# A change to a kernel

A Trainium2 kernel in raw Bass. Each change is traced through the code before it is run; then its result is given, and at the end why.

## The inputs

From the reference program:

~~~python
D_MODEL = 1024
BATCH = 1
SEQ = 256
DEPTH = 1
N_META = 16
GDN_HEADS = 8
GDN_DK = 128
GDN_DV = 128
CONV_WIDTH = 4
CHUNK = 64
ATT_HEADS = 8
ATT_KV_HEADS = 2
ATT_HD = 128
ATT_GROUP = ATT_HEADS // ATT_KV_HEADS
IDX_HEADS = 8
IDX_HD = 64
TOPK_MAX = 256
Q_BLOCK = 128
ROPE_THETA = 10000.0
D_FF = 4 * D_MODEL
EPS = 1e-6
GDN_QK_W = GDN_HEADS * GDN_DK
GDN_V_W = GDN_HEADS * GDN_DV
ATT_Q_W = ATT_HEADS * ATT_HD
ATT_KV_W = ATT_KV_HEADS * ATT_HD
SPLITS = (GDN_QK_W, GDN_QK_W, GDN_V_W, GDN_V_W, GDN_HEADS, GDN_HEADS,
          ATT_Q_W, ATT_KV_W, ATT_KV_W, IDX_HEADS * IDX_HD, IDX_HD, IDX_HEADS,
          D_MODEL, D_MODEL)
N_IN = sum(SPLITS)
DEPTH_2 = 2
N_A_LAYERS = DEPTH_2 // 2
N_B_LAYERS = DEPTH_2 - N_A_LAYERS
RET_HEADS = 4
RET_QK_DIM = D_MODEL // RET_HEADS
RET_V_DIM = 2 * RET_QK_DIM
RET_CHUNK = 128
DIFF_HEAD_DIM = 64
DIFF_HEADS = D_MODEL // (2 * DIFF_HEAD_DIM)
D_FF_2 = ((8 * D_MODEL // 3 + 127) // 128) * 128
CONV_WIDTH_2 = 3
ROPE_BASE = 10000.0
def setup_inputs(seed=0):
    out = dict(first_inputs(seed))
    for name, value in second_inputs(seed + 1).items():
        if name != "x":
            out[name + "_2"] = value
    return out
def setup_inputs(seed=0):
    import zlib
    import numpy as np
    out = dict(_drawn_inputs(seed))
    spreads = {}
    factors = {'post_mlp_norm': 2.693,
     'a_norm_post_2': 4.49,
     'kv_norm_2': 5.011,
     'b_norm_pre_2': 7.735,
     'b_norm_post_2': 63.671,
     'b_subln_2': 58.531,
     'ffn_norm_pre_2': 2.99,
     'ffn_norm_post_2': 4.402,
     'ffn_conv_b_2': 3.004}
    for name, (base, spread) in spreads.items():
        noise = np.random.default_rng([zlib.crc32(name.encode()), seed]).standard_normal(out[name].shape)
        drawn = base * np.exp(spread * noise) if base else spread * noise
        out[name] = __import__('jax').numpy.asarray(drawn.astype(out[name].dtype))
    for name, factor in factors.items():
        out[name] = (out[name] * factor).astype(out[name].dtype)
    return out
~~~

## The kernel

This version passes the check below. Parts that the changes do not touch are left out, as marked.

~~~python
import math
from contextlib import ExitStack
import numpy as np
import concourse.bass as bass
from concourse import mybir
F32 = mybir.dt.float32
F32R = mybir.dt.float32r
ALU = mybir.AluOpType
ACT = mybir.ActivationFunctionType
AX = mybir.AxisListType
P = 128
D = 1024
KT = D // P
NCOL = 256
META = 16
SEQ = 256
T1 = META + SEQ
H1 = 8
# ... lines 19 to 24 left out
FT2 = FF2 // P
LAMBDA_INIT = 0.8 - 0.6 * math.exp(-0.3)
BIG = 1e30
# ... lines 28 to 34 stand in the diff
for _name, _count in STREAM:
    FIRST[_name] = _at
    _at += _count
# ... lines 38 to 52 left out
CCOL = {}
_at = 0
for _name, _count in CONST1:
    CCOL[_name] = _at
# ... lines 57 to 60 left out
    CCOL[_name] = _at
# ... lines 62 to 66 left out
RETENTION = [("gate", 0), ("hi", 0), ("silu", 0), ("gate", 1), ("hi", 1), ("silu", 1), ("product", 0), ("readout", 0),
             ("gate", 2), ("hi", 2), ("silu", 2), ("product", 1), ("readout", 1), ("gate", 3), ("hi", 3), ("silu", 3),
             ("squares", 0), ("root", 0), ("product", 2), ("readout", 2), ("gate", 4), ("hi", 4), ("finish", 0),
             ("squares", 1), ("root", 1), ("product", 3), ("readout", 3), ("high", 0), ("gate", 5), ("hi", 5),
             ("low", 0), ("finish", 1), ("squares", 2), ("silu", 4), ("silu", 5), ("high", 1), ("gate", 6), ("hi", 6),
# ... lines 72 to 77 stand in the diff
        self.eng, self.sem, self.n = eng, sem, 0
    def link(self, ins):
        ins.then_inc(self.sem, 1)
        self.n = self.n + 1
        self.eng.wait_ge(self.sem, self.n)
def slots(eng, name, step, body=4, chain=None, links=0, lead=0):
    first, count = FIRST[name], dict(STREAM)[name]
# ... lines 85 to 88 left out
        before = chain.n if chain else 0
# ... lines 90 to 98 left out
def program(nc, stream, params, const1, const2, x_in, x_tok, gains, y_out):
    ctx = ExitStack()
    with ctx:
# ... lines 102 to 104 left out
        def at(name, off, shape, dt=F32):
            return nc.alloc_sbuf_tensor_at(name, shape, dt, offset=base + off)
# ... lines 107 to 118 left out
        eps = nxt("eps", [P, 2])
# ... lines 120 to 127 left out
        lamt = nxt("lamt", [P, 8])
# ... lines 129 to 134 left out
        rstd = nxt("rstd", [P, T1])
# ... lines 136 to 140 left out
        rhead = rstd[0:16]
        PC = -(-cursor[0] // 64) * 64
        c1 = at("c1", PC, [P, NC1])
# ... lines 144 to 147 left out
        B = HB + 8704
# ... lines 149 to 172 left out
        hf = at("hf", B + 96768, [P, 4, 2, SEQ])
# ... lines 174 to 206 left out
        rq = at("rq", B + 17408, [P, 8, SEQ])
        rk = at("rk", B + 25600, [P, 8, SEQ])
        rv = at("rv", B + 33792, [P, 2, 2048])
        rg = at("rg", B + 50176, [P, 16, SEQ])
        rp = at("rp", B + 66560, [P, 4, 384])
        ro = at("ro", B + 72704, [P, 16, SEQ])
# ... lines 213 to 225 left out
        x2hi = at("x2hi", B + 17408, [P, 8, SEQ], F32R)
        x2lo = at("x2lo", B + 25600, [P, 8, SEQ], F32R)
        dk = at("dk", B + 33792, [P, 8, SEQ])
        dq = at("dq", B + 41984, [P, 8, SEQ])
        dv = at("dv", B + 50176, [P, 2, 1024])
        lm2 = at("lm2", B + 58368, [P, 16, SEQ])
        am = at("am", B + 74752, [P, 8, SEQ])
        aT = at("aT", B + 84992, [P, 2, 2, P])
        lm2s = (at("lm2a", B + 100864, [P, 16, P]), lm2)
        ams = (at("ama", B + 109056, [P, 8, P]), am)
# ... lines 236 to 244 stand in the diff
        def sem(name):
            return ctx.enter_context(nc.semaphore(name))
        w_loaded = [sem(f"w_loaded{r}") for r in range(RAW_N)]
        hi_ready = sem("hi_ready")
        lo_ready = sem("lo_ready")
        slot_done = sem("slot_done")
        pair_free = [sem(f"pair_free{n}") for n in range(2)]
# ... lines 252 to 265 left out
        def S(name):
            if name not in named:
                named[name] = sem(name)
            return named[name]
        filled = [0] * 4
        USE = {}
        def use(bank, *names):
            for name in names:
                filled[bank] += 1
                USE[name] = (bank, filled[bank], 0)
# ... lines 276 to 284 left out
        def fill(name, it=0):
            bank, n, per = USE[name]
            if n > 1 or per:
                nc.tensor.wait_ge(aux_free[bank], n - 1 + it * per)
            return AUX[bank]
        def is_full(ins, name):
            ins.then_inc(aux_full[USE[name][0]], 1)
        def full(eng, name, it=0):
            bank, n, per = USE[name]
            eng.wait_ge(aux_full[bank], n + it * per)
            return AUX[bank]
        def is_free(ins, name):
            ins.then_inc(aux_free[USE[name][0]], 1)
        def pcol(name, n=0, count=1):
            return par[:, PCOL[name] + n:PCOL[name] + n + count]
        def pdyn(name, n, count=1):
# ... lines 301 to 305 left out
        ident = cst("ident")
# ... lines 307 to 327 left out
        for hh in range(16):
# ... lines 329 to 382 left out
        for hh in range(4):
            use(hh, f"rs{hh}")
        for hh in range(5):
# ... lines 386 to 390 left out
        use_turn("ffn0")
        use_turn("diff")
        for n in range(4):
# ... lines 394 to 407 stand in the diff
                return
            nc.scalar.wait_ge(w_loaded[s0 % 4], 16 * (s0 // 4 + 1) + 16 * it)
            if s0 >= RAW_N:
                nc.scalar.wait_ge(slot_done, s0 - RAW_N + 1 + 4 * it)
            nc.scalar.copy(whi[:, s0 % 4], raw[:, s0 % 4]).then_inc(hi_ready, 1)
        def load_lo(s0, it):
            if s0 >= NSLOT:
                return
            nc.vector.wait_ge(hi_ready, s0 + 1 + 4 * it)
            nc.vector.tensor_tensor(wlo[:, s0 % 4], raw[:, s0 % 4], whi[:, s0 % 4].bitcast(F32),
                                    ALU.subtract).then_inc(lo_ready, 1)
        def slot_in(s0, it):
            nc.tensor.wait_ge(lo_ready, s0 + 1 + 4 * it)
        def pair_in(u0, it, per):
            if u0 >= 2:
                nc.tensor.wait_ge(pair_free[u0 % 2], u0 // 2 + it * per)
        def mm3(out, s0, kt, cols, hi, lo, start, stop, swap=False):
# ... lines 425 to 432 left out
        def feature_slot(s0, pair, hi, lo, ready=None, pace=2):
            T = hi.shape[-1]
            step = pace if ready else KT
            for k1 in range(0, KT, step):
                if ready:
                    nc.tensor.wait_ge(S(ready), k1 // step + 1)
                for t in range(2):
                    for kt in range(k1, k1 + step):
                        ins = mm3(PS[pair][:, t, 0:T], s0, kt, slice(t * P, t * P + P), hi[:, kt], lo[:, kt], kt == 0,
                                  kt == KT - 1)
            return ins
        def token_slot(s0, out, hi, lo, cols, m, t0):
            for kt in range(KT):
                ins = mm3(out, s0, kt, cols, hi[:, kt, t0:t0 + m], lo[:, kt, t0:t0 + m], kt == 0, kt == KT - 1,
                          swap=True)
            return ins
# ... lines 449 to 455 stand in the diff
        for name, count in STREAM:
            pair_first[name] = n
            n += count // GROUP.get(name, 1)
        def pe_layer(name, hi, lo, body=4, lead=0, ready=None, pace=2, pre=None):
            def step(s0, it, j):
                u0 = pair_first[name] + j
                slot_in(s0, it)
                pair_in(u0, it, body // 2)
                feature_slot(s0, u0 % 2, hi, lo, ready=ready if j == 0 else None, pace=pace).then_inc(slot_done, 1)
# ... lines 465 to 476 stand in the diff
                    pair_in(u, 0, 0)
                end = min(4 * g + 4, kts)
                pe.wait_ge(S(ready), count(end))
                wh, wl = quarters(whi, s), quarters(wlo, s)
                for c in range(2):
                    for kt in range(4 * g, end):
                        xh, xl = (a[:, kt, c * P:c * P + P] for a in (hi, lo))
                        for n, (a, b) in enumerate(((xh, wh), (xh, wl), (xl, wh))):
                            ins = nc.tensor.matmul(PS[u % 2][:, c], a, b[:, kt - 4 * g], start=kt == 0 and n == 0,
# ... lines 486 to 491 stand in the diff
            for c in range(2):
                for b in range(4):
                    pe.wait_ge(S("h_" + tag), 4 * c + b + 1)
                    for q in range(2):
                        kt = 2 * b + q
# ... lines 497 to 502 left out
        def pe_spread(name):
            nc.tensor.wait_ge(S("r_" + name), 1)
            b = fill("rstd_" + name)
            for c in range(2):
                ins = nc.tensor.matmul(b[:, c * P:c * P + P], rcol[:, c:c + 1].to_broadcast([P, P]), ident, start=True,
                                       stop=True)
            is_full(ins, "rstd_" + name)
# ... lines 510 to 514 left out
        def bc(a, n):
            return a.unsqueeze(1).to_broadcast([a.shape[0], n, a.shape[1]])
        def wide(a, w):
            return a.rearrange("p (n w) -> p n w", w=w)
        def after(eng, name, it=0):
            bank, n, per = USE[name]
            eng.wait_ge(aux_free[bank], n + it * per)
        def pair_done(eng, u):
            eng.wait_ge(pair_free[u % 2], u // 2 + 1)
# ... lines 524 to 564 left out
        def pool_body(pool, own):
# ... lines 566 to 594 left out
            for k in range(2):
                def tail(s0, it, j):
# ... lines 597 to 604 left out
                    nc.gpsimd.tensor_tensor(flo[:, bass.ds(j + 4 * it, 1)], fu[:, s0 % 2].unsqueeze(1),
                                            fhi[:, bass.ds(j + 4 * it, 1)].bitcast(F32), ALU.subtract).then_inc(S("f_lo"), 1)
# ... lines 607 to 609 left out
                if k == 0:
                    pool.wait_ge(S("ndlo"), 1)
                    pool_gain(pool, "do")
        def act_pre(act, own, pre):
            for b in range(4):
                k = full(act, f"turn_{pre}{b}")
                for q in range(2):
                    kt = 2 * b + q
                    ins = nc.scalar.activation(xhi[:, kt, 0:SEQ], k[:, q * SEQ:q * SEQ + SEQ], ACT.Copy,
                                               scale=pcol(PRE_GAIN[pre], kt))
# ... lines 620 to 623 left out
            nc.scalar.activation(rcol[:], s2[:], ACT.Sqrt, scale=1.0 / D, bias=eps[:, 0:1]).then_inc(S("root_" + pre), 1)
# ... lines 625 to 632 left out
        def act_high_mix(act):
            for c in range(4):
                act.wait_ge(S("xf_mix"), c + 1)
                a = slice(2 * c, 2 * c + 2)
                nc.scalar.copy(xhi[:, a], xf[:, a]).then_inc(S("xhi_mix"), 1)
        def act_layer_out(act, own, name, pre=None):
# ... lines 639 to 647 stand in the diff
                        else:
                            act.wait_ge(S("tile_" + tag), half + 1)
                        n = 2 * half + c
                        nc.scalar.activation(junk[:, c * 512:c * 512 + 512], PS[u % 2][:, c], ACT.Square, accum_out=ss[:, n:n + 1])\
                            .then_inc(S("ss_" + tag), 1)
                        if half:
                            act.wait_ge(S("ss_" + tag), n + 1)
                            nc.scalar.activation(rc[:, c:c + 1], ss[:, n:n + 1], ACT.Sqrt, scale=1.0 / D,
                                                 bias=bs[:, c:c + 1]).then_inc(S("root_" + tag), 1)
# ... lines 657 to 663 left out
        def act_body(act, own):
            act.wait_ge(set_up, 1)
            nc.scalar.activation(gtmp[:, 2, 0, 1:2], eps[:, 0:1], ACT.Sqrt)
            for c in range(4):
# ... lines 668 to 670 left out
                nc.scalar.activation(sq[:, a], h[:, a], ACT.Square).then_inc(S("sq_mix"), 1)
# ... lines 672 to 677 left out
            act.wait_ge(slot_done, 1)
            nc.scalar.copy(ik[:], PS[0][:, 0, 0:T1])
            nc.scalar.copy(smf[0:24], PS[0][0:24, 1, 0:T1]).then_inc(pair_free[0], 1)
            load_hi(3, 0)
            act.wait_ge(par_in, 16)
            def conv(s0, it, j):
# ... lines 684 to 687 left out
                for t in range(2):
                    col = (2 * j + t) * 4 + 3 + it * 32
                    ins = nc.scalar.activation(ctmp[:, u0 % 2, t], PS[u0 % 2][:, t, 0:T1], ACT.Copy,
                                               scale=pdyn("conv", col))
# ... lines 692 to 793 left out
        def pv_count(t, hh):
            return t * 6 + (hh // 4) * 3 + hh % 4 + 1
# ... lines 796 to 859 left out
        def act_head_squares(act, tag, g):
            after(act, f"o2_{g}" if tag == "ng" else f"dp1_{g}")
            src, squares, _, _ = HEADS[tag]
            a = slice(4 * g, 4 * g + 4)
            nc.scalar.activation(squares[:, a], src[:, a], ACT.Square).then_inc(S(tag + "sq"), 1)
        def head_norm_act(act, tag):
            src, _, hi, _ = HEADS[tag]
            act_head_root(act, tag + "sum", 8, SEQ, 1.0 / P)
            for n in range(4):
                after(act, f"{tag}{n}")
                a = slice(2 * n, 2 * n + 2)
                nc.scalar.copy(hi[:, a], src[:, a]).then_inc(S(tag + "hi"), 1)
        def act_second(act, own):
# ... lines 873 to 877 left out
            def values(s0, it, j):
                u0 = pair_first["rv"] + j
                act.wait_ge(slot_done, s0 + 1 + 4 * it)
                for c in range(2):
                    ins = nc.scalar.activation(rv[:, c, bass.ds(j * NCOL + 4 * NCOL * it, NCOL)],
                                               PS[u0 % 2][:, c, 0:NCOL], ACT.Copy, scale=rcol[:, c:c + 1])
                ins.then_inc(pair_free[u0 % 2], 1)
                load_hi(s0 + 3, it)
# ... lines 886 to 888 left out
            def silu(j):
                pair_done(act, pair_first["rg"] + j)
                g = rg[:, 2 * j:2 * j + 2]
                nc.scalar.activation(g, g, ACT.Silu).then_inc(S("rg"), 1)
# ... lines 893 to 906 left out
            def high(hh):
                a = slice(4 * hh, 4 * hh + 4)
                act.wait_ge(S("ro_done"), hh + 1)
                nc.scalar.copy(rhi[:, a], ro[:, a]).then_inc(S("rhi"), 1)
            todo = {"hi": slot_hi, "silu": silu, "readout": readout, "root": root, "high": high}
            for name, n in RETENTION:
                if name in todo:
# ... lines 914 to 932 stand in the diff
                    act.wait_ge(S("rmax2"), 2 * n + t + 1)
                    for q in range(4 * n, 4 * n + 4):
# ... lines 935 to 973 stand in the diff
            def high(q, row, n0, it):
                act.wait_ge(S("f_prod"), n0 + 1 + 4 * it)
                nc.scalar.copy(fhi[:, row], fu[:, q].unsqueeze(1)).then_inc(S("f_hi"), 1)
            def conv(s0, it, j):
# ... lines 978 to 982 left out
                act.wait_ge(pair_free[u0 % 2], u0 // 2 + 1 + 2 * it)
                if n0 >= 2:
                    act.wait_ge(S("f_prod"), n0 - 1 + 4 * it)
                for t in range(2):
                    ins = nc.scalar.activation(ft[:, p, t], fy[:, p, t], ACT.Identity,
                                               scale=pdyn(f"f_conv{k}", (t * FT2 + j) * 3 + 2 + 12 * it),
                                               bias=pdyn(f"f_bias{k}", t * FT2 + j + 4 * it))
# ... lines 990 to 999 left out
        def dve_mix(dve, own):
            for n in range(2):
                dve.wait_ge(S("sq_mix"), 2 * n + 2)
                a, b = slice(4 * n, 4 * n + 2), slice(4 * n + 2, 4 * n + 4)
                nc.vector.tensor_tensor(sq[:, a], sq[:, a], sq[:, b], ALU.add).then_inc(S("sum_mix"), 1)
# ... lines 1005 to 1020 left out
                    scaled(c + 1)
                low(c)
# ... lines 1023 to 1031 stand in the diff
                        dve.wait_ge(S("ht_in"), 16)
                    for c in range(2):
                        dve.wait_ge(S("ss_" + tag), 2 * half + c + 1)
                        ins = nc.vector.tensor_tensor(yt[:, c, a], PS[u % 2][:, c], gp[:, a], ALU.mult)
                        if c:
                            ins.then_inc(pair_free[u % 2], 1)
# ... lines 1038 to 1040 left out
                        if half:
                            dve.wait_ge(S("root_" + tag), c + 1)
                            own.link(nc.vector.reciprocal(rc[:, c:c + 1], rc[:, c:c + 1]))
                            for b in range(4):
                                f = slice(256 * b, 256 * b + 256)
                                nc.vector.scalar_tensor_tensor(ht[:, c, f], yt[:, c, f], rc[:, c:c + 1], ht[:, c, f],
                                                               ALU.mult, ALU.add).then_inc(S("h_" + tag), 1)
# ... lines 1048 to 1051 left out
            for b in range(4):
                dve.wait_ge(S("xhi_" + pre), b + 1)
                k = AUX[USE[f"turn_{pre}{b}"][0]]
                for q in range(2):
                    kt = 2 * b + q
# ... lines 1057 to 1061 left out
            nc.vector.reciprocal(rcol[:], rcol[:]).then_inc(S("r_" + pre), 1)
            if pre != "diff":
                dve.wait_ge(S("xlo_" + pre), KT)
# ... lines 1065 to 1375 left out
        def dve_second(dve, own):
# ... lines 1377 to 1398 left out
            def gate(j):
                s, u = FIRST["rg"] + j, pair_first["rg"] + j
                dve.wait_ge(slot_done, s + 1)
                nc.vector.tensor_tensor(rg[:, 2 * j:2 * j + 2], PS[u % 2][:, :, 0:SEQ], bc(rstd[:, 0:SEQ], 2),
                                        ALU.mult).then_inc(pair_free[u % 2], 1)
                if j < 3:
                    load_lo(s + 3, 0)
            def finish(hh):
# ... lines 1407 to 1410 left out
                dve.wait_ge(S("rg"), 2 * hh + 2)
                nc.vector.tensor_tensor(ro[:, a], ro[:, a], rg[:, a], ALU.mult).then_inc(S("ro_done"), 1)
# ... lines 1413 to 1419 left out
                if name in todo:
                    todo[name](n)
# ... lines 1422 to 1450 stand in the diff
                    for c in range(2):
                        name = f"ds{t}_{n}_{c}"
                        b = full(dve, name)
                        is_free(nc.vector.scalar_tensor_tensor(lm2s[t][:, 4 * n + c:4 * n + c + 3:2, 0:W],
                                                               wide(b[:], SEQ)[:, :, 0:W], 64 ** -0.5, bc(past, 2),
                                                               ALU.mult, ALU.add), name)
                    for c in range(2):
# ... lines 1458 to 1468 stand in the diff
                                                     lamt[:, 4:5], None, ALU.mult))
                    for hh in (2 * n, 2 * n + 1):
                        ins = nc.vector.tensor_scalar(lm2s[t][:, 2 * hh + 1, 0:W], lm2s[t][:, 2 * hh + 1, 0:W],
                                                      dinv2[:, t, hh:hh + 1], None, ALU.mult)
                    own.link(ins)
                    for hh in (2 * n, 2 * n + 1):
# ... lines 1475 to 1484 stand in the diff
                p = s0 % 2
                dve.wait_ge(slot_done, s0 + 1 + 4 * it)
                nc.vector.tensor_tensor(fy[:, p], PS[u0 % 2][:, :, 0:SEQ], bc(rstd[:, 0:SEQ], 2), ALU.mult)\
                    .then_inc(pair_free[u0 % 2], 1)
# ... lines 1489 to 1503 left out
        def pe_norm_mix(pe):
            b = fill("norm_mix")
            keep_warm("small", 10)
            for kt in (0, 1, 4, 5):
                if kt % 4 == 0:
                    pe.wait_ge(S("sum_mix"), kt // 4 + 1)
# ... lines 1510 to 1808 left out
        def pe_head_sums(pe, name, parts, T, heads):
            b = fill(name)
            n = 0
            for src, sem_name, count in parts:
                for hh in range(8):
                    if count:
                        pe.wait_ge(S(sem_name), count)
# ... lines 1816 to 1822 left out
        def pe_head_norm(pe, tag, layer):
            pe_head_sums(pe, tag + "sum", ((HEADS[tag][1], tag + "sq", None),), SEQ, 8)
            keep_warm(layer, 8)
            pe.wait_ge(S(tag + "r"), 1)
            for n in range(4):
                b = fill(f"{tag}{n}")
                for q in range(2):
                    ins = nc.tensor.matmul(b[:, q * SEQ:(q + 1) * SEQ],
                                           ident[0:8, 2 * n + q:2 * n + q + 1].to_broadcast([8, P]), rhead[0:8, 0:SEQ],
# ... lines 1832 to 1843 stand in the diff
        def pe_second(pe):
            x_hi, x_lo = xhi[:, :, 0:SEQ], xlo[:, :, 0:SEQ]
            pe_layer("rq", x_hi, x_lo, ready="xlo_ret", pace=1, pre="ret")
# ... lines 1847 to 1859 left out
            def gate(j):
# ... lines 1861 to 1863 left out
                feature_slot(s, u % 2, x_hi, x_lo).then_inc(slot_done, 1)
            def product(hh):
                after(pe, f"rs{hh}")
                for e in range(2):
                    b = fill(f"ro{hh}_{e}")
                    for q in range(2):
                        a = slice((4 * hh + 2 * e + q) * P, (4 * hh + 2 * e + q + 1) * P)
                        lo = slice(q * SEQ, q * SEQ + P)
                        up = slice(q * SEQ + P, (q + 1) * SEQ)
# ... lines 1873 to 1885 left out
                if name in todo:
                    todo[name](n)
            pe_post_layer(pe, "ro", rhi, rlo, "rlo", 16, lambda end: end // 4)
# ... lines 1889 to 1900 stand in the diff
                        b = fill(f"ds{t}_{n}_{c}")
                        r = slice(64 * c, 64 * c + 64)
                        for q in range(2):
# ... lines 1904 to 1919 stand in the diff
                        for c in range(1 + t):
                            ins = nc.tensor.matmul(b[:, (g % 4) * P:(g % 4) * P + P], dv[:, c, g * P:g * P + P],
                                                   aT[:, g % 2, c], start=c == 0, stop=c == t)
                        if g % 4 == 3:
# ... lines 1924 to 1931 stand in the diff
            pe_layer(f"fu{k}", xhi[:, :, 0:SEQ], xlo[:, :, 0:SEQ], lead=2, ready=f"xlo_ffn{k}", pace=1, pre=f"ffn{k}")
            pe_post_layer(pe, f"fd{k}", fhi, flo, "f_lo", FT2, lambda end: FT2 * k + end)
# ... lines 1934 to 1952 left out
def slots_of(w):
    k, n = w.shape
    if k % D:
        w = np.concatenate([w, np.zeros((-k % D, n), w.dtype)])
        k = w.shape[0]
    return w.reshape(k // D, KT, P, n // NCOL, NCOL).transpose(3, 0, 2, 1, 4).reshape(-1, P, KT, NCOL)
# ... lines 1959 to 1964 stand in the diff
def constants():
    f = np.float32
    i = np.arange(P)
    same16 = (i[:, None] // 16) == (i[None, :] // 16)
    up = i[:, None] <= i[None, :]
    c = {"ident": np.eye(P), "window": np.tile(np.arange(32) == 15, (P, 1)), "upper": up, "upper16": up & same16, "ones16": same16,
         "spread": (i[:, None] == i[None, :] % 16), "head": i[:, None] // 16 == np.arange(8)[None, :]}
# ... lines 1972 to 1978 left out
    for tag, dim in (("a", 128), ("i", 64)):
# ... lines 1980 to 1983 left out
        for m in range(P):
            lo = m % dim < dim // 2
# ... lines 1986 to 1997 left out
    return (np.concatenate([np.asarray(c[n], f) for n, _ in CONST1], 1),
            np.concatenate([np.asarray(c[n], f) for n, _ in CONST2], 1))
def laid_out(v):
    w = v["w_in"][0]
    at = np.cumsum([0, 1024, 1024, 1024, 1024, 8, 8, 1024, 256, 256, 512, 64, 8, 1024, 1024])
# ... lines 2003 to 2005 left out
    kv = v["w_kv_2"]
    parts = {"small": small, "qkv": w[:, 0:3072], "iq": iq, "av": av, "ak": ak, "aq": aq, "z": gz, "ga": gate_a,
# ... lines 2008 to 2020 stand in the diff
        assert s.shape[0] == count, (name, s.shape, count)
        made.append(s)
    cols = {"pre_mix": tiles_of(v["pre_mix_norm"][0]),
# ... lines 2024 to 2026 left out
            "kv": tiles_of(v["kv_norm_2"]), "b_pre": tiles_of(v["b_norm_pre_2"][0]),
            "subln": tiles_of(v["b_subln_2"][0]),
            "alog": np.tile(v["a_log"][0][None], (P, 1)), "dtb": np.tile(v["dt_bias"][0][None], (P, 1)),
            "lam": np.tile(v["b_lambda_2"][0].reshape(1, 256), (P, 1))}
# ... lines 2031 to 2034 left out
    c1, c2 = constants()
# ... lines 2036 to 2038 left out
    return {"gains": np.tile(np.stack(post)[:, None], (1, P, 1)),
# ... lines 2040 to 2053 left out
~~~

## The check

Each version is built for the chip and then run in the instruction-level simulator with its race detector on. The run must end, and the outputs must be finite and agree with the reference within bounds. A version can fail by a data race, a semaphore race, a deadlock, NaN or inf, wrong values, a read of memory that it has not written, or a refusal by the build. The simulator fills memory that was never written with NaN and refuses most reads of bytes that still belong to an earlier tile. The race detector takes semaphore waits and drains, with what follows from them, as order. Queue order serves between TensorE's matmuls and transposes, except in the row-tile case below; on another engine it does not order a compute instruction's write after an earlier compute instruction's read, whatever the distance. It also counts as data races, when nothing orders them, two engines on one PSUM bank and 32-partition quadrant, reads included; two matmuls from different row tiles of one tiling mode into one bank and quadrant; and two Pool instructions in which different Q7 cores both read or both write the same 16 partitions, the cores being counted from each operand's start partition. A wait on an engine's compute instruction covers its earlier compute instructions. Most reads of SBUF or PSUM bytes last written under another tensor's name are refused, padding included.

## Change 1, to the kernel above

~~~diff
--- before.py
+++ after.py
@@ -28,7 +28,7 @@
 TAKEN = -3e38
 STREAM = [("small", 1), ("qkv", 12), ("iq", 2), ("av", 1), ("ak", 1), ("aq", 4), ("gb", 4), ("z", 4),
           ("ga", 4), ("wbd", 4), ("wbg", 4), ("wout", 4), ("up", 16), ("down", 16), ("rq", 4), ("rk", 4),
-          ("rv", 8), ("rg", 8), ("ro", 8), ("fu0", 22), ("fd0", 12), ("dk", 4), ("dq", 4), ("dv", 4),
+          ("rv", 8), ("rg", 8), ("ro", 8), ("fu0", 22), ("fd0", 12), ("dkq", 8), ("dv", 4),
           ("do", 4), ("fu1", 22), ("fd1", 12)]
 FIRST = {}
 _at = 0
@@ -72,6 +72,8 @@
              ("low", 1), ("root", 2), ("squares", 3), ("finish", 2), ("gate", 7), ("hi", 7), ("root", 3), ("silu", 6),
              ("silu", 7), ("high", 2), ("finish", 3), ("low", 2), ("high", 3), ("low", 3)]
 GATE_SLOTS = [(name, j) for name in ("gb", "z", "ga") for j in range(4)]
+DIFF = [("dk", 0), ("dk", 1), ("dk", 2), ("dq", 0), ("dq", 1), ("dq", 2), ("dk", 3), ("dq", 3)]
+HEAD_STEPS = [(t, 2 * n + q) for n in range(4) for t in range(2) for q in range(2)]
 CHUNKS = [(META, P), (META + P, P), (0, META)]
 class Chain:
     def __init__(self, eng, sem):
@@ -236,9 +238,9 @@
         dstat = at("dstat", B + 113152, [P, 4, 2, 16])
         dmax, dsum, dinv, dinv2 = (dstat[:, n] for n in range(4))
         do = at("do", B + 17408, [P, 8, SEQ])
-        dsq = at("dsq", B + 92672, [P, 8, SEQ])
-        dhi = at("dhi", B + 76288, [P, 8, SEQ], F32R)
-        dlo = at("dlo", B + 84480, [P, 8, SEQ], F32R)
+        dsq = at("dsq", B + 25600, [P, 8, SEQ])
+        dhi = at("dhi", B + 33792, [P, 8, SEQ], F32R)
+        dlo = at("dlo", B + 41984, [P, 8, SEQ], F32R)
         HEADS = {"ng": (og, gsq, ghi, glo), "nd": (do, dsq, dhi, dlo)}
         PS = [ctx.enter_context(nc.psum_tensor(f"lin{n}", [P, 2, 512], F32)) for n in range(2)]
         AUX = [ctx.enter_context(nc.psum_tensor(f"aux{n}", [P, 512], F32)) for n in range(4)]
@@ -394,14 +396,15 @@
             for t in range(2):
                 for c in range(2):
                     use(2 * t + c, f"ds{t}_{n}_{c}")
-        for t in range(2):
-            for hh in range(H1):
+        for n in range(4):
+            for t, hh in HEAD_STEPS[4 * n:4 * n + 4]:
                 use(hh % 2, f"dt{t}_{hh}")
                 if hh % 4 == 3:
-                    use(2 + hh // 4, f"dp{t}_{hh // 4}")
-        use(0, "ndsum")
-        for n in range(4):
-            use((n + 1) % 4, f"nd{n}")
+                    use(2 + t, f"dp{t}_{hh // 4}")
+            if n >= 2:
+                use(0, f"ndsum{n - 2}")
+                use(1, f"nd{2 * n - 4}")
+                use(0, f"nd{2 * n - 3}")
         use_turn("ffn1")
         def load_hi(s0, it):
             if s0 >= NSLOT:
@@ -449,7 +452,7 @@
         POST = {"wout": "postmix", "down": "postmlp", "ro": "postret", "do": "postdiff", "fd0": "postffn0",
                 "fd1": "postffn1"}
         PRE_GAIN = {"mlp": "pre_mlp", "ret": "a_pre", "ffn0": "f_pre0", "diff": "kv", "ffn1": "f_pre1"}
-        LAYER_OF = {"mlp": "up", "ret": "rq", "ffn0": "fu0", "diff": "dk", "ffn1": "fu1"}
+        LAYER_OF = {"mlp": "up", "ret": "rq", "ffn0": "fu0", "diff": "dkq", "ffn1": "fu1"}
         GROUP = {"wout": 2, "down": 8, "ro": 4, "do": 2, "fd0": 6, "fd1": 6}
         pair_first = {}
         n = 0
@@ -465,12 +468,17 @@
                 if pre and j == 0:
                     pe_spread(pre)
             slots(nc.tensor, name, step, body, lead=lead)
+        def part_of(name, j):
+            if name == "do":
+                return j % 2, j // 2
+            return j // GROUP[name], j % GROUP[name]
         def quarters(w, s0):
             return w[:, s0 % 4].rearrange("p (k a) n -> p k (a n)", a=2)
-        def pe_post_layer(pe, name, hi, lo, ready, kts, count):
+        def pe_post_layer(pe, name, hi, lo, ready, kts, count, between=None):
             tag, group = POST[name], GROUP[name]
             for j in range(dict(STREAM)[name]):
-                s, g, half = FIRST[name] + j, j % group, j // group
+                s = FIRST[name] + j
+                half, g = part_of(name, j)
                 u = pair_first[name] + half
                 slot_in(s, 0)
                 if g == 0:
@@ -486,6 +494,8 @@
                                                    stop=kt == kts - 1 and n == 2)
                     if c == 0 and g == group - 1:
                         ins.then_inc(S("tile_" + tag), 1)
+                    if c == 0 and between:
+                        between(j)
                 ins.then_inc(slot_done, 1)
         def pe_turn(pe, tag, pre):
             banks = [fill(f"turn_{pre}{b}") for b in range(4)]
@@ -639,9 +649,10 @@
             tag, group, count = POST[name], GROUP[name], dict(STREAM)[name]
             nc.scalar.activation(gtmp[:, 2, 0, 1:2], eps[:, 0:1], ACT.Sqrt)
             for j in range(count):
-                s, half = FIRST[name] + j, j // group
+                s = FIRST[name] + j
+                half, g = part_of(name, j)
                 u = pair_first[name] + half
-                if j % group == group - 1:
+                if g == group - 1:
                     for c in range(2):
                         if c:
                             act.wait_ge(slot_done, s + 1)
@@ -914,19 +925,11 @@
                     todo[name](n)
             act_layer_out(act, own, "ro", "ffn0")
             act_ffn(act, own, 0)
-            for j in range(4):
-                s = FIRST["dk"] + j
-                if j == 2:
-                    for b in range(4):
-                        after(act, f"turn_diff{b}")
-                    for kt in range(KT):
-                        ins = nc.scalar.activation(x2hi[:, kt], hf[:, kt // 2, kt % 2], ACT.Copy, scale=pcol("b_pre", kt))
-                    ins.then_inc(S("x2hi"), 1)
-                load_hi(s + 3, 0)
-            act.wait_ge(S("lam"), 1)
-            nc.scalar.activation(lamt[:, 2:4], lamt[:, 0:2], ACT.Exp).then_inc(S("lam_exp"), 1)
-            for j in range(4):
-                load_hi(FIRST["dq"] + j + 3, 0)
+            for b in range(4):
+                after(act, f"turn_diff{b}")
+            for kt in range(KT):
+                nc.scalar.activation(x2hi[:, kt], hf[:, kt // 2, kt % 2], ACT.Copy, scale=pcol("b_pre", kt))\
+                    .then_inc(S("x2hi"), 1)
             def exponentials(n):
                 for t in range(2):
                     W = P + t * P
@@ -935,39 +938,65 @@
                         ins = nc.scalar.activation(lm2s[t][:, q, 0:W], lm2s[t][:, q, 0:W], ACT.Exp,
                                                    bias=dmax[:, t, q:q + 1], accum_out=dsum[:, t, q:q + 1])
                     ins.then_inc(S("exp2"), 1)
-            for j in range(4):
+            def values(j):
                 s, u = FIRST["dv"] + j, pair_first["dv"] + j
                 act.wait_ge(slot_done, s + 1)
                 for c in range(2):
                     ins = nc.scalar.activation(dv[:, c, j * NCOL:(j + 1) * NCOL], PS[u % 2][:, c, 0:NCOL], ACT.Copy,
                                                scale=rcol[:, c:c + 1])
                 ins.then_inc(pair_free[u % 2], 1)
-                if j < 3:
-                    load_hi(s + 3, 0)
-                if j:
-                    exponentials(j - 1)
+                load_hi(s + 3, 0)
+            def turned(n):
+                for t, hh in HEAD_STEPS[4 * n:4 * n + 4]:
+                    W = P + t * P
+                    b = full(act, f"dt{t}_{hh}")
+                    k = HEAD_STEPS.index((t, hh))
+                    if k >= 2:
+                        weighted_sum_done(act, k - 2)
+                    is_free(nc.scalar.copy(aT[:, hh % 2, 0:1 + t], wide(b[:, 0:W], P)), f"dt{t}_{hh}")
+            def heads_out(g):
+                for t in range(2):
+                    b = full(act, f"dp{t}_{g}")
+                    is_free(nc.scalar.copy(do[:, 4 * g:4 * g + 4, t * P:t * P + P], wide(b[:], P)), f"dp{t}_{g}")
+                for t in range(2):
+                    after(act, f"dp{t}_{g}")
+                a = slice(4 * g, 4 * g + 4)
+                nc.scalar.activation(dsq[:, a], do[:, a], ACT.Square).then_inc(S("ndsq"), 1)
+            def heads_root(g):
+                pair_done(act, pair_first["dkq"] + 7)
+                b = full(act, f"ndsum{g}")
+                if g:
+                    for n in (0, 1):
+                        full(act, f"nd{n}")
+                is_free(nc.scalar.activation(rhead[0:4, 0:SEQ], b[0:4, 0:SEQ], ACT.Sqrt, scale=1.0 / P,
+                                             bias=eps[0:4, 0:1]), f"ndsum{g}")
+            def heads_high(g):
+                for n in (2 * g, 2 * g + 1):
+                    after(act, f"nd{n}")
+                    a = slice(2 * n, 2 * n + 2)
+                    nc.scalar.copy(dhi[:, a], do[:, a]).then_inc(S("ndhi"), 1)
+            for j in range(8):
+                load_hi(FIRST["dkq"] + j + 3, 0)
+                if j == 1:
+                    act.wait_ge(S("lam"), 1)
+                    nc.scalar.activation(lamt[:, 2:4], lamt[:, 0:2], ACT.Exp).then_inc(S("lam_exp"), 1)
+                if j >= 5:
+                    exponentials(j - 5)
+            values(0)
             exponentials(3)
-            for t in range(2):
-                W = P + t * P
-                for hh in range(H1 + 1):
-                    if hh < H1:
-                        b = full(act, f"dt{t}_{hh}")
-                        if hh >= 2 or t:
-                            done = hh - 2 if hh >= 2 else hh + 6
-                            if done % 4 == 3:
-                                full(act, f"dp{t if hh >= 2 else t - 1}_{done // 4}")
-                            else:
-                                act.wait_ge(S("dp_mm"), pv_count(t if hh >= 2 else t - 1, done))
-                        is_free(nc.scalar.copy(aT[:, hh % 2, 0:1 + t], wide(b[:, 0:W], P)), f"dt{t}_{hh}")
-                    if hh % 4 == 0 and hh:
-                        g = hh // 4 - 1
-                        b = full(act, f"dp{t}_{g}")
-                        is_free(nc.scalar.copy(do[:, 4 * g:4 * g + 4, t * P:t * P + P], wide(b[:], P)), f"dp{t}_{g}")
-                        if t:
-                            act_head_squares(act, "nd", g)
-                if t == 0:
-                    load_hi(FIRST["dv"] + 6, 0)
-            head_norm_act(act, "nd")
+            values(1)
+            turned(0)
+            values(2)
+            turned(1)
+            heads_out(0)
+            turned(2)
+            heads_root(0)
+            values(3)
+            heads_high(0)
+            turned(3)
+            heads_out(1)
+            heads_root(1)
+            heads_high(1)
             act_layer_out(act, own, "do", "ffn1")
             act_ffn(act, own, 1)
         def act_ffn(act, own, k):
@@ -1023,9 +1052,10 @@
         def dve_layer_out(dve, own, name, pre=None):
             tag, group, count = POST[name], GROUP[name], dict(STREAM)[name]
             for j in range(count):
-                s, half = FIRST[name] + j, j // group
+                s = FIRST[name] + j
+                half, g = part_of(name, j)
                 u = pair_first[name] + half
-                if j % group == group - 1:
+                if g == group - 1:
                     a = slice(half * 512, half * 512 + 512)
                     if half == 0:
                         dve.wait_ge(S("gain_" + tag), 16)
@@ -1422,29 +1452,15 @@
             dve.wait_ge(lo_ready, FIRST["ro"] + 3)
             dve_layer_out(dve, own, "ro", "ffn0")
             dve_ffn(dve, own, 0)
-            for name, dst in (("dk", dk), ("dq", dq)):
-                for j in range(4):
-                    s, u = FIRST[name] + j, pair_first[name] + j
-                    if name == "dk" and j == 2:
-                        dve.wait_ge(S("x2hi"), 1)
-                        for kt in range(KT):
-                            ins = nc.vector.scalar_tensor_tensor(x2lo[:, kt], hf[:, kt // 2, kt % 2], pcol("b_pre", kt),
-                                                                 x2hi[:, kt].bitcast(F32), ALU.mult, ALU.subtract)
-                        ins.then_inc(S("x2lo"), 1)
-                    dve.wait_ge(slot_done, s + 1)
-                    nc.vector.tensor_tensor(dst[:, 2 * j:2 * j + 2], PS[u % 2][:, :, 0:SEQ], bc(rstd[:, 0:SEQ], 2),
-                                            ALU.mult).then_inc(pair_free[u % 2], 1)
-                    load_lo(s + 3, 0)
-                if name == "dk":
-                    for n in range(2):
-                        own.link(nc.vector.tensor_tensor(am[:, n, 0:64], pcol("lam", 128 * n, 64),
-                                                         pcol("lam", 128 * n + 64, 64), ALU.mult))
-                    nc.vector.tensor_reduce(lamt[:, 0:2].unsqueeze(2), am[:, 0:2, 0:64], AX.X, ALU.add)\
-                        .then_inc(S("lam"), 1)
-            dve.wait_ge(S("lam_exp"), 1)
-            own.link(nc.vector.scalar_tensor_tensor(lamt[:, 4:5], lamt[:, 2:3], LAMBDA_INIT, lamt[:, 3:4], ALU.add,
-                                                    ALU.subtract))
-            for n in range(4):
+            def project(k):
+                name, j = DIFF[k]
+                dst = dk if name == "dk" else dq
+                s, u = FIRST["dkq"] + k, pair_first["dkq"] + k
+                dve.wait_ge(slot_done, s + 1)
+                nc.vector.tensor_tensor(dst[:, 2 * j:2 * j + 2], PS[u % 2][:, :, 0:SEQ], bc(rstd[:, 0:SEQ], 2),
+                                        ALU.mult).then_inc(pair_free[u % 2], 1)
+                load_lo(s + 3, 0)
+            def masked(n):
                 for t in range(2):
                     W = P + t * P
                     past = cst("past2", t=c2, lo=t * SEQ, n=W)
@@ -1458,11 +1474,9 @@
                         after(dve, f"ds{t}_{n}_{c}")
                     nc.vector.tensor_reduce(dmax[:, t, 4 * n:4 * n + 4].unsqueeze(2), lm2s[t][:, 4 * n:4 * n + 4, 0:W],
                                             AX.X, ALU.max, negate=True).then_inc(S("rmax2"), 1)
-                if n < 3:
-                    load_lo(FIRST["dv"] + n + 3, 0)
-            for t in range(2):
-                W = P + t * P
-                for n in range(4):
+            def difference(n):
+                for t in range(2):
+                    W = P + t * P
                     dve.wait_ge(S("exp2"), 2 * n + t + 1)
                     own.link(nc.vector.reciprocal(dinv[:, t, 4 * n:4 * n + 4], dsum[:, t, 4 * n:4 * n + 4]))
                     own.link(nc.vector.tensor_scalar(dinv2[:, t, 2 * n:2 * n + 2], dinv[:, t, 4 * n + 1:4 * n + 4:2],
@@ -1475,10 +1489,66 @@
                         nc.vector.scalar_tensor_tensor(ams[t][:, hh, 0:W], lm2s[t][:, 2 * hh, 0:W],
                                                        dinv[:, t, 2 * hh:2 * hh + 1], lm2s[t][:, 2 * hh + 1, 0:W],
                                                        ALU.mult, ALU.subtract).then_inc(S("am"), 1)
+            def heads_norm(g):
+                a = slice(4 * g, 4 * g + 4)
+                dve.wait_ge(S("ndsq"), g + 1)
+                own.link(nc.vector.tensor_scalar(do[:, a], do[:, a], pcol("subln"), 1.0 - LAMBDA_INIT, ALU.mult, ALU.mult))
+                after(dve, f"ndsum{g}")
+                nc.vector.reciprocal(rhead[0:4, 0:SEQ], rhead[0:4, 0:SEQ]).then_inc(S("ndr"), 1)
+            def heads_low(g):
+                for n in (2 * g, 2 * g + 1):
+                    a = slice(2 * n, 2 * n + 2)
+                    b = full(dve, f"nd{n}")
+                    is_free(nc.vector.tensor_tensor(do[:, a], do[:, a], wide(b[:], SEQ), ALU.mult), f"nd{n}")
+                for n in (2 * g, 2 * g + 1):
+                    a = slice(2 * n, 2 * n + 2)
+                    dve.wait_ge(S("ndhi"), n + 1)
+                    nc.vector.tensor_tensor(dlo[:, a], do[:, a], dhi[:, a].bitcast(F32), ALU.subtract)\
+                        .then_inc(S("ndlo"), 1)
+            for k in range(2):
+                project(k)
+            for n in range(2):
+                own.link(nc.vector.tensor_tensor(am[:, n, 0:64], pcol("lam", 128 * n, 64), pcol("lam", 128 * n + 64, 64),
+                                                 ALU.mult))
+            nc.vector.tensor_reduce(lamt[:, 0:2].unsqueeze(2), am[:, 0:2, 0:64], AX.X, ALU.add).then_inc(S("lam"), 1)
+            for kt in range(KT):
+                dve.wait_ge(S("x2hi"), kt + 1)
+                ins = nc.vector.scalar_tensor_tensor(x2lo[:, kt], hf[:, kt // 2, kt % 2], pcol("b_pre", kt),
+                                                     x2hi[:, kt].bitcast(F32), ALU.mult, ALU.subtract)
+            ins.then_inc(S("x2lo"), 1)
+            project(2)
+            project(3)
+            dve.wait_ge(S("lam_exp"), 1)
+            own.link(nc.vector.scalar_tensor_tensor(lamt[:, 4:5], lamt[:, 2:3], LAMBDA_INIT, lamt[:, 3:4], ALU.add,
+                                                    ALU.subtract))
+            project(4)
+            masked(0)
+            project(5)
+            masked(1)
+            project(6)
+            difference(0)
+            masked(2)
+            project(7)
+            difference(1)
+            load_lo(FIRST["dv"] + 3, 0)
+            masked(3)
+            difference(2)
+            load_lo(FIRST["dv"] + 4, 0)
+            difference(3)
+            load_lo(FIRST["dv"] + 5, 0)
+            heads_norm(0)
             load_lo(FIRST["dv"] + 6, 0)
-            dve_head_norm(dve, own, "nd", "subln")
+            heads_low(0)
+            heads_norm(1)
+            heads_low(1)
             dve_layer_out(dve, own, "do", "ffn1")
             dve_ffn(dve, own, 1)
+        def weighted_sum_done(eng, k):
+            t, hh = HEAD_STEPS[k]
+            if hh % 4 == 3:
+                full(eng, f"dp{t}_{hh // 4}")
+            else:
+                eng.wait_ge(S("dp_mm"), sum(h % 4 != 3 for _, h in HEAD_STEPS[:k + 1]))
         def dve_ffn(dve, own, k):
             def conv(s0, it, j):
                 u0 = pair_first[f"fu{k}"] + j
@@ -1832,12 +1902,14 @@
                                            start=True, stop=True)
                 is_full(ins, f"{tag}{n}")
             keep_warm(layer, 6)
-        def pe_token_slot(name, s0, it, j, hi, lo):
+        def pe_token_slot(name, s0, it, j, hi, lo, middle=None):
             u0 = pair_first[name] + j
             slot_in(s0, it)
             pair_in(u0, it, 2)
             for c in range(2):
                 ins = token_slot(s0, PS[u0 % 2][:, c, 0:NCOL], hi, lo, slice(0, NCOL), P, c * P)
+                if middle and c == 0:
+                    middle()
             ins.then_inc(slot_done, 1)
         def pe_tokens(pe, name, hi, lo):
             slots(pe, name, lambda s0, it, j: pe_token_slot(name, s0, it, j, hi, lo))
@@ -1889,12 +1961,17 @@
             pe_turn(pe, "postret", "ffn0")
             pe_ffn(pe, 0)
             pe_turn(pe, "postffn0", "diff")
-            pe_layer("dk", x_hi, x_lo, ready="xlo_diff", pace=1, pre="diff")
-            pe.wait_ge(S("x2lo"), 1)
-            pe_layer("dq", x2hi, x2lo)
-            for n in range(4):
-                pe_token_slot("dv", FIRST["dv"] + n, 0, n, x_hi, x_lo)
-                pair_done(pe, pair_first["dq"] + n)
+            def project(k):
+                s, u = FIRST["dkq"] + k, pair_first["dkq"] + k
+                slot_in(s, 0)
+                pair_in(u, 0, 0)
+                hi, lo = (x_hi, x_lo) if DIFF[k][0] == "dk" else (x2hi, x2lo)
+                if k == 3:
+                    pe.wait_ge(S("x2lo"), 1)
+                feature_slot(s, u % 2, hi, lo, ready=None if k else "xlo_diff", pace=1).then_inc(slot_done, 1)
+            def scores(n):
+                for name in ("dk", "dq"):
+                    pair_done(pe, pair_first["dkq"] + DIFF.index((name, n)))
                 for t in range(2):
                     W = P + t * P
                     for c in range(2):
@@ -1904,16 +1981,17 @@
                             ins = nc.tensor.matmul(b[:, q * SEQ:q * SEQ + W], dq[r, 2 * n + q, t * P:t * P + P],
                                                    dk[r, 2 * n + q, 0:W], start=True, stop=True)
                         is_full(ins, f"ds{t}_{n}_{c}")
-            for t in range(2):
-                for hh in range(H1 + 1):
-                    if hh < H1:
-                        pe.wait_ge(S("am"), t * H1 + hh + 1)
+            def weighted(n):
+                for k in range(4 * n, 4 * n + 5):
+                    if k < 4 * n + 4:
+                        t, hh = HEAD_STEPS[k]
+                        pe.wait_ge(S("am"), k + 1)
                         b = fill(f"dt{t}_{hh}")
                         for c in range(1 + t):
                             ins = nc.tensor.transpose(b[:, c * P:c * P + P], ams[t][:, hh, c * P:c * P + P], ident)
                         is_full(ins, f"dt{t}_{hh}")
-                    if hh:
-                        g = hh - 1
+                    if k > 4 * n:
+                        t, g = HEAD_STEPS[k - 1]
                         after(pe, f"dt{t}_{g}")
                         name = f"dp{t}_{g // 4}"
                         b = fill(name) if g % 4 == 0 else AUX[USE[name][0]]
@@ -1924,8 +2002,50 @@
                             is_full(ins, name)
                         else:
                             ins.then_inc(S("dp_mm"), 1)
-            pe_head_norm(pe, "nd", "do")
-            pe_post_layer(pe, "do", dhi, dlo, "ndlo", KT, lambda end: end // 2)
+            def heads_sum(g):
+                pe.wait_ge(S("ndsq"), g + 1)
+                b = fill(f"ndsum{g}")
+                for q in range(4):
+                    a = CCOL["window"] + 15 - q
+                    ins = nc.tensor.matmul(b[0:4, 0:SEQ], c1[:, a:a + 4], dsq[:, 4 * g + q], start=q == 0, stop=q == 3)
+                is_full(ins, f"ndsum{g}")
+            def heads_spread(g):
+                pe.wait_ge(S("ndr"), g + 1)
+                for n in (2 * g, 2 * g + 1):
+                    b = fill(f"nd{n}")
+                    for q in range(2):
+                        r = 2 * (n % 2) + q
+                        ins = nc.tensor.matmul(b[:, q * SEQ:(q + 1) * SEQ], ident[0:4, r:r + 1].to_broadcast([4, P]),
+                                               rhead[0:4, 0:SEQ], start=True, stop=True)
+                    is_full(ins, f"nd{n}")
+            def values(j, middle=None):
+                pe_token_slot("dv", FIRST["dv"] + j, 0, j, x_hi, x_lo, middle)
+            def between(j):
+                if j == 0:
+                    heads_sum(1)
+                if j == 1:
+                    heads_spread(1)
+            project(0)
+            pe_spread("diff")
+            for k in range(1, 5):
+                project(k)
+            scores(0)
+            project(5)
+            scores(1)
+            project(6)
+            project(7)
+            scores(2)
+            values(0)
+            scores(3)
+            values(1)
+            weighted(0)
+            values(2)
+            weighted(1)
+            weighted(2)
+            heads_sum(0)
+            values(3, lambda: heads_spread(0))
+            weighted(3)
+            pe_post_layer(pe, "do", dhi, dlo, "ndlo", KT, lambda end: end // 2, between)
             pe_turn(pe, "postdiff", "ffn1")
             pe_ffn(pe, 1)
         def pe_ffn(pe, k):
@@ -1959,6 +2079,11 @@
 def halves_of(w):
     w = np.concatenate([w, np.zeros((-w.shape[0] % 512, D), w.dtype)])
     return w.reshape(-1, 4, P, 2, 512).transpose(3, 0, 2, 1, 4).reshape(-1, P, KT, NCOL)
+def mixed_of(k, q):
+    s = {"dk": slots_of(k), "dq": slots_of(q)}
+    return np.stack([s[name][j] for name, j in DIFF])
+def turned_halves_of(w):
+    return halves_of(w).reshape(2, 2, P, KT, NCOL).transpose(1, 0, 2, 3, 4).reshape(-1, P, KT, NCOL)
 def pairs_of(w):
     g, u = w[:, :FF2].reshape(D, FT2, P), w[:, FF2:].reshape(D, FT2, P)
     return slots_of(np.stack([g, u], 2).reshape(D, 2 * FF2))
@@ -2008,13 +2133,17 @@
              "gb": gate_b, "wbd": v["w_branch_dsa"][0], "wbg": v["w_branch_gdn"][0], "wout": v["w_out"][0],
              "up": v["w_up"][0], "down": v["w_down"][0], "rq": ain[:, 0:1024], "rk": ain[:, 1024:2048],
              "rv": ain[:, 2048:4096], "rg": ain[:, 4096:6144], "ro": v["a_w_out_2"][0],
-             "fd0": v["ffn_w_down_2"][0], "fd1": v["ffn_w_down_2"][1], "dk": kv[:, 0:1024], "dv": kv[:, 1024:2048],
-             "dq": v["b_w_q_2"][0], "do": v["b_w_out_2"][0]}
+             "fd0": v["ffn_w_down_2"][0], "fd1": v["ffn_w_down_2"][1], "dv": kv[:, 1024:2048],
+             "do": v["b_w_out_2"][0]}
     made = []
     for name, count in STREAM:
         if name[:2] == "fu":
             s = pairs_of(v["ffn_w_up_2"][int(name[2])])
-        elif name in ("wout", "down", "ro", "do", "fd0", "fd1"):
+        elif name == "dkq":
+            s = mixed_of(kv[:, 0:1024], v["b_w_q_2"][0])
+        elif name == "do":
+            s = turned_halves_of(parts[name])
+        elif name in ("wout", "down", "ro", "fd0", "fd1"):
             s = halves_of(parts[name])
         else:
             s = slots_of(parts[name])
~~~

### Trace

1. The diff in order.
- STREAM: "dk" 4 and "dq" 4 become "dkq" 8. DIFF orders its slots; HEAD_STEPS orders (t, hh) as n, t, q.
- `dsq`, `dhi`, `dlo` move to B+25600, B+33792, B+41984.
- AUX use order: dt in HEAD_STEPS order, dp on banks 2+t, and ndsum0/nd0/nd1 and ndsum1/nd2/nd3 on banks 0/1/0.
- `part_of`, `pe_post_layer(between)`, `act_layer_out`, `dve_layer_out`: "do" slots alternate halves.
- ACT, DVE and PE: the attention is pipelined by head pair, and its norm runs in two groups of four heads.
- Host: `mixed_of`, `turned_halves_of`.

2. Host order. `halves_of` gives index half*2+g for "do". `reshape(2, 2, ...).transpose(1, 0, ...)` makes it g*2+half, and `part_of` returns `j % 2, j // 2`, so the two agree. `mixed_of` stacks by DIFF, as do PE and DVE `project`. "dkq" contributes 8 pairs, as dk and dq did, so later pair parities hold.

3. Do the new addresses hit live data? `do` (17408..25600) lies on x2hi, dsq (25600..33792) on x2lo, dhi (33792..41984) on dk, dlo (41984..50176) on dq. `heads_out(0)` on ACT waits for dp0_0, which PE fills after project(7), so x2hi and x2lo have been read; DVE's read of x2hi precedes its `x2lo` increment, on which PE waited. dhi is written after nd0 is free, and nd0 is filled after scores(3), the last reader of dk. dlo waits for `full(dve, "nd…")`, likewise after scores(3). Every slice is written under its new name before PE reads it.

4. lm2a (100864..109056) overlaps hf (96768..104960), and masked(0) now comes sooner. Does DVE overwrite hf after its own read with only queue order? The x2lo loop's last instruction increments `x2lo`, PE waits on it at k == 3, and masked(0) waits for ds0_0_0, filled after project(4). ACT's hf reads increment `x2hi`, awaited eight times. That orders both. The temporary use of `am` is closed by `lam`, then `lam_exp`, before difference(0).

5. On ACT, x2hi is now written before the loop over the dkq slots. `after(act, f"turn_diff{b}")` covers it: the turn follows fd0 on PE, so fd0's operands have been read.

6. Early slots. Let s be FIRST["dkq"]. Slots s..s+2 are loaded beforehand. ACT j=0 splits s+3; j=1 splits s+4 and only then waits for `lam`, which DVE gives after project(1), whose `load_lo` needs s+4. That is no cycle. PE project(3) needs x2lo, made before DVE's project(2). ACT j=5 issues `load_hi(s+8)` before exponentials(0), so DVE project(5) can load it. exponentials(0) needs masked(0), which needs scores(0), queued after project(4); its pairs are DIFF indices 0 and 3. Middle trip: scores(2) needs indices 2 and 5 and follows project(7); masked(2) precedes DVE's project(7), but PE's project(7) needs only index 5's pair free. Closed.

7. Late slots. `load_lo(dv+3)` needs ACT values(0), which follows exponentials(2), which needs masked(2), issued earlier by DVE. `load_lo(dv+4)` needs values(1), after exponentials(3), after masked(3): already issued. `load_lo(dv+5)` needs values(2), after turned(0); weighted(0) needs `am` 1..4, all from difference(0). `load_lo(dv+6)` needs values(3), whose PE half contains heads_spread(0), waiting for `ndr` 1; DVE's heads_norm(0) is ahead of that load. ACT splits dv+6 inside values(3), before heads_high(0) waits for DVE's heads_low(0). No cycle forms.

8. aT has two slots, hh % 2. Step k rewrites the slot of step k-2; `weighted_sum_done(act, k - 2)` waits. k=2 needs dp_mm 1, which PE gives after transposing step 1. k=7 waits on step 5, (0,3), through full dp0_0. k=15 waits on step 13, (0,7), through dp0_1. The count skips h % 4 == 3, just as PE's increment does. `am` increments run n, t, q, matching k+1.

9. dv before use: weighted(n) reads head columns 2n and 2n+1, slot n. PE's `after(pe, f"dt{t}_{g}")` rests on ACT's copy in turned(n), and ACT's values(n) comes earlier: values(0), values(1), turned(0), values(2), turned(1), turned(2), values(3), turned(3). A wait covers the earlier ACT writes.

10. Bank order. Bank 0 after the ds tiles: dt0_0, dt1_0, dt0_2, dt1_2, dt0_4, dt1_4, ndsum0, nd1, dt0_6, dt1_6, ndsum1, nd3. PE fills in that order. Bank 1 has nd0 between dt1_5 and dt0_7, and nd2 last. Banks 2 and 3 hold dp0 and dp1 apart; heads_out(0) frees both before turned(2). Each fill waits for the preceding free, so ACT and DVE increments cannot be exchanged.

11. The norm. Window column 15 is one, so the slice at 15-q puts head q's sum on row q; four rows, `b[0:4]`. `ident[0:4, r:r+1]` with r = 2*(n%2)+q selects that row. rhead lies in rstd: `pair_done(act, pair_first["dkq"] + 7)` covers DVE's last rstd reads. Before heads_root(1) overwrites rhead, ACT waits for full nd0 and nd1, PE's last reads. DVE scales `do` after `ndsq`, so ACT's square has read it, and `own.link` precedes the multiply by nd. `dlo` waits for `ndhi`, which follows nd's free.

12. "do" output. j=0 and j=1 open pairs in separate banks; the Trainium skill's PSUM page says a start clears only its own bank's bits, so interleaving preserves the sums. ndlo is awaited at 2, 2, 4, 4. between(0) needs ndsq 2, from heads_out(1) after weighted(3); between(1) needs ndr 2, whose chain ends at heads_sum(1), already issued. tile increments fall at j=2 and j=3, as ACT expects with half+1. Slot do+3 is split in left-out lines of the layer-out loops.

13. Pool starts `pool_gain(pool, "do")` at ndlo 1, now while heads 4..7 are unfinished. Is its target on dv, am or aT? The address of gp is in left-out lines, so this stays open. yt and junk against the new dhi and dlo are equally unseen.

14. Forecast. The printed lines give no cycle, no unordered overlap and no misordered bank. The riskiest new access is rhead's reuse, closed by `full(act, f"nd{n}")`; the hf overlap closes through x2lo and ds0_0_0. The remaining doubt is the gain buffer. A pass is expected.

Verdict before the run: it passes the check (chance of passing: 79 in 100).

### Result

The version passed the check. It also gave the right result on a Trainium2 chip.

## Why change 1 passed

A near version deadlocked:

~~~text
DeadlockException: Deadlock detected!
simulate(): machine quiescent with 12 timeline(s) still parked — deadlock:
  Core 0: PE waits for ACT, ACT waits for PE.
  The program has branches, so an instruction said to be still to come may never run.
  Core 0: PE is stuck at I-11324 (Matmult, kernel.py:1989): aux_free1 (Sem114) is 77 and must be >= 79. ACT I-2082 (TensorCopy, kernel.py:956) would add 1, but comes 1 instruction after I-2081, where ACT is stuck; 7 more instructions would add to it.
[cut]
~~~

From that version to this one:

~~~diff
--- before.py
+++ after.py
@@ -402,8 +402,8 @@
                 if hh % 4 == 3:
                     use(2 + t, f"dp{t}_{hh // 4}")
-            if n % 2:
-                use(n // 2, f"ndsum{n // 2}")
-                for k in (n - 1, n):
-                    use(1 - n // 2, f"nd{k}")
+            if n >= 2:
+                use(0, f"ndsum{n - 2}")
+                use(1, f"nd{2 * n - 4}")
+                use(0, f"nd{2 * n - 3}")
         use_turn("ffn1")
         def load_hi(s0, it):
@@ -990,7 +990,7 @@
             turned(1)
             heads_out(0)
+            turned(2)
             heads_root(0)
             values(3)
-            turned(2)
             heads_high(0)
             turned(3)
@@ -1903,5 +1903,5 @@
                 is_full(ins, f"{tag}{n}")
             keep_warm(layer, 6)
-        def pe_token_slot(name, s0, it, j, hi, lo):
+        def pe_token_slot(name, s0, it, j, hi, lo, middle=None):
             u0 = pair_first[name] + j
             slot_in(s0, it)
@@ -1909,4 +1909,6 @@
             for c in range(2):
                 ins = token_slot(s0, PS[u0 % 2][:, c, 0:NCOL], hi, lo, slice(0, NCOL), P, c * P)
+                if middle and c == 0:
+                    middle()
             ins.then_inc(slot_done, 1)
         def pe_tokens(pe, name, hi, lo):
@@ -2017,6 +2019,6 @@
                                                rhead[0:4, 0:SEQ], start=True, stop=True)
                     is_full(ins, f"nd{n}")
-            def values(j):
-                pe_token_slot("dv", FIRST["dv"] + j, 0, j, x_hi, x_lo)
+            def values(j, middle=None):
+                pe_token_slot("dv", FIRST["dv"] + j, 0, j, x_hi, x_lo, middle)
             def between(j):
                 if j == 0:
@@ -2040,8 +2042,7 @@
             values(2)
             weighted(1)
-            values(3)
+            weighted(2)
             heads_sum(0)
-            weighted(2)
-            heads_spread(0)
+            values(3, lambda: heads_spread(0))
             weighted(3)
             pe_post_layer(pe, "do", dhi, dlo, "ndlo", KT, lambda end: end // 2, between)
~~~

The riskiest point is the numbering of the AUX banks. `fill` makes PE wait for the bank's `aux_free` to reach `n - 1`, and `n` comes from the order of the `use` calls for that bank, so PE must issue that bank's fills in that order.

Here the `if n >= 2:` block places `ndsum0`, `nd0`, `nd1` after the `dt` tiles of heads 4 and 5. PE issues `weighted(2)`, `heads_sum(0)`, then `values(3, lambda: heads_spread(0))`, which is the same order. ACT matches it with `turned(2)` before `heads_root(0)`.

The near version registered them under `if n % 2:`, with `nd0` and `nd1` both on bank 1 (`1 - n // 2` at n = 1), ahead of `dt0_5`. Its PE still issued `weighted(2)` before `heads_spread(0)`. The fill of `dt0_5` therefore needed two more frees, for `nd0` and `nd1`, which PE would fill only later. That is the message's "is 77 and must be >= 79".

Those two frees belong to DVE's `heads_low(0)`. The message names ACT's copy only because it raises the same counter; ACT is likely held in `turned(2)` waiting for `dt0_5`. The rule comes from the code: `fill` counts frees and does not know whose they are.

The trace in hindsight. The forecast was right. Step 10 decided it: recounted, bank 0 runs dt1_4, ndsum0, nd1, dt0_6 and bank 1 has nd0 between dt1_5 and dt0_7, matching PE's issue order. Steps 6 and 7 supply the rest, that no engine's queue blocks that order. Step 12 (slot do+3) and step 13 (gain buffer, `yt` and `junk` addresses) rested on left-out lines and were left open. The pass settles both for the simulator, and the right result on the chip shows no harm there in that run.

To carry over. When work is pipelined over banks whose waits are numbered by registration order, list each bank's registrations beside the filling engine's issue order, and check that the draining engines reach those tiles in an order that lets each fill proceed.
